# A change to a kernel

A Trainium2 kernel in raw Bass. Each change is traced through the code before it is run; then its result is given, and at the end why.

## The inputs

From the reference program:

~~~python
D_MODEL = 1024
BATCH = 1
SEQ = 1024
DEPTH = 1
HEAD_DIM = 64
D_A = D_MODEL // 4
D_B = 3 * D_MODEL // 8
D_C = 3 * D_MODEL // 8
D_MIX = D_A + D_B + D_C
N_HEADS_A = D_A // HEAD_DIM
N_BLOCKS_B = D_B // HEAD_DIM
N_HEADS_C = D_C // HEAD_DIM
CHUNK = 128
CONV_B = 4
LRU_C = 8.0
LORA_W = 64
LORA_A = 64
LORA_G = 128
D_FF = 2816
CONV_FF = 3
N_MOD = 6
EPS = 1e-6
LN_EPS = 1e-5
GN_EPS = 64e-5
P_A = 2 * D_A
P_B = 2 * D_B
P_C = 3 * D_C + LORA_W + LORA_A + LORA_G
P_IN = P_A + P_B + P_C
_first_inputs = first_inputs
_narrow_inputs = first_inputs
CHUNK_2 = 64
D_MIX_2 = D_MODEL
S5_WIDTH = D_MIX_2 // 2
S5_GROUP = 16
S5_GROUPS = S5_WIDTH // S5_GROUP
S5_STATE = 64
S5_DT_MIN = 0.001
S5_DT_MAX = 0.1
RET_WIDTH = D_MIX_2 - S5_WIDTH
RET_HEADS = 4
RET_DV = RET_WIDTH // RET_HEADS
RET_DK = RET_DV // 2
D_IN = S5_WIDTH + 2 * RET_HEADS * RET_DK + 2 * RET_WIDTH
CONV_W = 3
ROPE_BASE = 10000.0
DEEPNORM_ALPHA = (2.0 * DEPTH) ** 0.25
DEEPNORM_BETA = (8.0 * DEPTH) ** -0.25
def setup_inputs(seed=0):
    out = dict(first_inputs(seed))
    for name, value in second_inputs(seed + 1).items():
        if name != "x":
            out[name + "_2"] = value
    return out
def setup_inputs(seed=0):
    import zlib
    import numpy as np
    out = dict(_drawn_inputs(seed))
    spreads = {}
    factors = {'rwkv_k_k': 2.694, 's5_lambda_re_2': 3.237, 's5_glu_b_2': 8.0, 's5_out_gain_2': 4.303}
    for name, (base, spread) in spreads.items():
        noise = np.random.default_rng([zlib.crc32(name.encode()), seed]).standard_normal(out[name].shape)
        drawn = base * np.exp(spread * noise) if base else spread * noise
        out[name] = __import__('jax').numpy.asarray(drawn.astype(out[name].dtype))
    for name, factor in factors.items():
        out[name] = (out[name] * factor).astype(out[name].dtype)
    return out
~~~

## The kernel

This version passes the check below. Parts that the changes do not touch are left out, as marked.

~~~python
from contextlib import ExitStack
import numpy as np
# ... lines 3 to 8 stand in the diff
P = 128
D = 1024
S = 1024
DT = D // P
FF = 2816
FT = FF // P
HD = 64
EPS = 1e-6
# ... lines 17 to 20 left out
CH = 128
NC = S // CH
# ... lines 23 to 33 left out
COL = {}
_at = 0
for _name, _n in VECTORS:
    COL[_name] = _at
    _at += _n
NVEC = _at
# ... lines 40 to 89 left out
def build(nc, a):
    with ExitStack() as ctx:
        sems, counts = {}, {}
        def E(name):
            if name not in sems:
                sems[name] = ctx.enter_context(nc.semaphore(name))
            return sems[name]
        def sb(name, shape, dt=F32):
            return ctx.enter_context(nc.sbuf_tensor(name, shape, dt))
        W = sb("work", [P, 48, S])
        par = sb("par", [P, NVEC])
        cst = sb("cst", [P, NCONST])
        sm = sb("small", [P, 320])
# ... lines 103 to 107 left out
        PT = [ctx.enter_context(nc.psum_tensor(f"pt{i}", [P, S], F32)) for i in range(4)]
        def w(slot):
            return W[:, slot, :]
        def col(name, i=0, n=1):
            return par[:, COL[name] + i:COL[name] + i + n]
        def const(name):
            at, n = CONST[name]
            return cst[:, at:at + n]
        def small(at, n=1):
            return sm[:, at:at + n]
        def bank(b):
            return PT[b // 2][:, (b % 2) * 512:(b % 2) * 512 + 512]
        MOD, G1, G2, OMM, CLRU, NCLRU, OMKA, EPSC, PMID, PEND, STAT = 0, 48, 56, 64, 76, 80, 84, 88, 92, 116, 140
        X, H = 0, 8
        U, V, XR, G, T, RR, KK, VV = 16, 18, 20, 23, 26, 29, 32, 35
        RING = 38
        NRING = 4
        MODRING = 44
        XWA, XG, RSTD, CB = 46, 47, 47, 37
        Z, B, GG, BV = 8, 11, (14, 15, 18), 19
        T1, T2, T3, T4, T5 = 22, 26, 27, 28, 44
        CA, CB_, CC, CD = (22, 26, 27), (28, 46, 47), (40, 42, 43), (44, 45, 41)
        Y1 = (16, 17, 23, 24, 25, 11, 12, 13)
        plan, place, ordinal = [], {}, {}
# ... lines 132 to 137 left out
        def pt(name):
            return PT[place[name] % 4]
# ... lines 140 to 199 left out
        def did(eng, ins, name):
            counts[name] = counts.get(name, 0) + 1
            ins.then_inc(E(name), 1)
            eng.wait_ge(E(name), counts[name])
            return counts[name]
        def filled(eng, name):
            eng.wait_ge(E("pt_filled"), place[name] + 1)
# ... lines 207 to 219 left out
        for name, src, n in [("vA", a["w_v"], 2)] + [
                (nm, a["w_in"][j], 1) for nm, j in
                [("uA0", 0), ("uA1", 1)] + [(f"xr{i}", 4 + i) for i in range(3)] + [(f"yg{i}", 7 + i) for i in range(3)]
                + [(f"c{j}", 10 + j) for j in C_ORDER]]:
# ... lines 224 to 227 left out
        def ring_wait(pe, name):
            slot = ring_at[name] % NRING
            n = sum(1 for o, _, _ in ring[:ring_ord[name] + 1] if ring_at[o] % NRING == slot)
            pe.wait_ge(E(f"ring{slot}"), 16 * n)
        def stats_matmuls(pe, name, src, n, weights, ready, per=1):
            src = [src + k for k in range(n)] if isinstance(src, int) else src
            claim(pe, name)
            for k in range(n):
                if ready:
                    pe.wait_ge(E(ready[0]), ready[1] + per * (k + 1))
                for h in range(2):
                    ins = pe.matmul(pt(name)[:, h * 512:h * 512 + 512], weights, w(src[k])[:, h * 512:h * 512 + 512],
                                    start=(k == 0), stop=(k == n - 1), skip_group_check=True)
            ins.then_inc(E("pt_filled"), 1)
        def linear(pe, name, weights, rhs_slots, wait=None):
# ... lines 243 to 287 left out
        def core_pool(pool):
# ... lines 289 to 292 left out
            for c in range(NC):
                tt = slice(c * CH, (c + 1) * CH)
                for i in range(3):
# ... lines 296 to 298 left out
                    for h in range(2):
                        rows = slice(64 * h, 64 * h + 64)
                        dst = w(CD[i])[rows, 512:1024].rearrange("p (x n) -> p x n", x=2)[:, :, h * P:h * P + P]
                        did(pool, pool.tensor_copy(dst, both(B, i, 21, tt)[rows]), "bk_padded")
        def core_act(act):
            act.wait_ge(E("core_zeroed"), 9)
            for c in range(NC):
# ... lines 306 to 316 left out
                for i in range(3):
                    act.wait_ge(E("zu_done"), 3 * c + i + 1)
                    for h in range(2):
                        dst = w(CD[i])[:, h * 256:h * 256 + 256].rearrange("p (x n) -> p x n", x=2)[:, :, h * 64:h * 64 + 64]
# ... lines 321 to 325 left out
        def core_dve(dve):
            def V_(ins, name="dve_step"):
                return did(dve, ins, name)
# ... lines 329 to 334 left out
            for c in range(NC):
                tt = slice(c * CH, (c + 1) * CH)
                for h in range(2):
                    for i in range(3):
                        q = 3 * c + i
                        src = bank_t(i) if h == 0 else bank_x(i)
# ... lines 341 to 374 left out
        def core_pe(pe):
            pe.wait_ge(E("pt_emptied_dve"), ordinal["bon2"])
            pe.wait_ge(E("core_zeroed"), 9)
            for c in range(NC):
# ... lines 379 to 385 left out
                for h in range(2):
                    for i in range(3):
                        q = 3 * c + i
                        dst = bank_t(i) if h == 0 else bank_x(i)
# ... lines 390 to 460 left out
            pe.wait_ge(E("o_kept"), 3 * NC)
            pe.wait_ge(E("state_new"), 3 * NC)
        def after_core_sp(sp):
# ... lines 464 to 472 stand in the diff
                stats_matmuls(pe, f"gv{i}", RR + i, 1, const("block_mean"), ("gn_squares", i))
            pe.wait_ge(E("wo_in"), 16 * 8)
            pe.wait_ge(E("y_c"), 3)
# ... lines 476 to 483 stand in the diff
        def rms_act(act, squares, wait_x, k_rstd):
            for k in range(8):
                act.wait_ge(E(wait_x[0]), wait_x[1] + k + 1)
                did(act, act.activation(w(squares[k]), w(X + k), ACT.Square), "squares")
            act.wait_ge(E("rstd_recip"), k_rstd)
            did(act, act.activation(w(RSTD), w(RSTD), ACT.Sqrt), "rstd_sqrt")
        def after_core_act(act):
            for i in range(3):
                act.wait_ge(E("pt_emptied_dve"), ordinal[f"gm{i}"])
                did(act, act.activation(w(RR + i), w(Z + i), ACT.Square), "gn_squares")
                act.wait_ge(E("gn_recip"), i + 1)
                did(act, act.activation(w(RR + i), w(RR + i), ACT.Sqrt), "gn_sqrt")
# ... lines 496 to 502 stand in the diff
            def V_(ins, name="dve_step"):
                return did(dve, ins, name)
            for i in range(3):
                dve.wait_ge(E("o_kept"), 3 * (NC - 1) + i + 1)
                filled(dve, f"gm{i}")
                V_(dve.tensor_tensor(w(Z + i), w(Z + i), pt(f"gm{i}")[:, :], ALU.subtract), "pt_emptied_dve")
                filled(dve, f"gv{i}")
                V_(dve.tensor_scalar(w(RR + i), pt(f"gv{i}")[:, :], GN_EPS, None, ALU.add), "pt_emptied_dve")
                V_(dve.reciprocal(w(RR + i), w(RR + i)), "gn_recip")
                dve.wait_ge(E("gn_sqrt"), i + 1)
                V_(dve.scalar_tensor_tensor(w(Z + i), w(Z + i), col("rwkv_ln_w", i), w(RR + i), ALU.mult, ALU.mult))
                V_(dve.scalar_tensor_tensor(w(Z + i), w(Z + i), col("rwkv_ln_b", i), w(BV + i), ALU.add, ALU.add))
                V_(dve.tensor_tensor(w(B + i), w(Z + i), w(GG[i]), ALU.mult), "y_c")
            for m in range(8):
# ... lines 517 to 523 stand in the diff
            filled(dve, name)
            did(dve, dve.tensor_scalar(w(RSTD), pt(name)[:, :], 1.0 / D, EPS, ALU.mult, ALU.add), "pt_emptied_dve")
            did(dve, dve.reciprocal(w(RSTD), w(RSTD)), "rstd_recip")
# ... lines 527 to 584 stand in the diff
                down(j, False)
        def ffn_act(act, t, cw, cb):
# ... lines 587 to 617 stand in the diff
                for u in range(2):
                    m = j * 2 + u
                    x = W[:, bass.ds(m + X, 1), :].rearrange("p a n -> p (a n)")
                    dve.wait_ge(E("ffn_down_filled"), m + (1 + 8 * t))
                    if alpha is None:
                        ins = dve.scalar_tensor_tensor(x, PT[u][:, :], gain(m), x, ALU.mult, ALU.add)
                    else:
                        ins = dve.scalar_tensor_tensor(x, x, alpha, PT[u][:, :], ALU.mult, ALU.add)
                    ins.then_inc(E("ffn_out"), 1)
        UST, COS_, SIN_, BR, BRS = 8, 12, 13, 14, 15
        Q2, K2, CLS, TMP, V2, GATE, VW = 16, 18, 24, 25, 26, 30, 34
# ... lines 629 to 633 left out
        PWR = flat20[:, 2288:2576].rearrange("p (j g) -> p j g", j=9)
        PWI = flat20[:, 2576:2864].rearrange("p (j g) -> p j g", j=9)
# ... lines 636 to 652 left out
        def mixer2_sp(sp):
            sp.wait_ge(E("ffn_out"), 8)
            for n, it in enumerate(ring2):
                if n >= 2:
                    sp.wait_ge(E("pt_filled"), place["b2" + ring2[n - 2]] + 1)
                sp.dma_start(w(RING2 + n % 2), a["w_in_2"][PROJ2[it]]).then_inc(E(f"ring2_{n % 2}"), 16)
                if n == 1:
                    sp.dma_start(w(23)[:, 512:640], a["s5_cols"]).then_inc(E("s5_in"), 16)
                    sp.dma_start(W[:, 40:42, :], a["s5_bc"]).then_inc(E("s5_in"), 16)
                    sp.dma_start(NROW, a["n_row"]).then_inc(E("s5_in"), 16)
                    sp.dma_start(W[:, VW:VW + 4, :], a["w_v_2"]).then_inc(E("v2_in"), 16)
                if it == "q0":
                    for q in range(4):
                        sp.wait_ge(E("pt_emptied_act"), ordinal[f"b2u{q}"])
# ... lines 667 to 675 left out
            sp.wait_ge(E("pt_filled"), place["yy3"] + 1)
            sp.dma_start(W[:, GLUW:GLUW + 2, :], a["w_glu"]).then_inc(E("glu_in"), 16)
            sp.dma_start(W[:, CLS:CLS + 2, :], a["rope"]).then_inc(E("rope_in"), 16)
            sp.dma_start(w(RETC)[:, 0:768], a["ret"]).then_inc(E("ret_in"), 16)
            sp.wait_ge(E("pt_filled"), place["ro3"] + 1)
# ... lines 681 to 688 stand in the diff
            sp.wait_ge(E("out"), 128)
        def mixer2_pool(pool):
            def G_(ins, name="pool_step"):
                return did(pool, ins, name)
            pool.wait_ge(E("ffn_out"), 8)
# ... lines 694 to 698 left out
            for q in range(4):
# ... lines 700 to 708 left out
                def view(slot):
                    return w(slot).rearrange("p (g j c) -> p g j c", g=8, j=8)
                if q > 0:
                    pool.wait_ge(E("pt_filled"), place[f"brs{q - 1}"] + 1)
                    pool.wait_ge(E("s5_demod"), q)
                for dst, m1, m2, op, sem in ((BR, QR, QI, ALU.add, "br_ready"), (BRS, QI, QR, ALU.subtract, "brs_ready")):
                    G_(pool.tensor_tensor(view(dst), bc(B1), pw(m1, True), ALU.mult))
                    G_(pool.tensor_tensor(view(TMP), bc(B2), pw(m2, True), ALU.mult))
                    G_(pool.tensor_tensor(view(dst), view(dst), view(TMP), op), sem)
# ... lines 718 to 732 stand in the diff
            xs = range(X, X + 8)
            ringn = [0]
            def proj2(it):
# ... lines 736 to 739 left out
            def per_group(name, fn):
# ... lines 741 to 743 left out
                ins.then_inc(E("pt_filled"), 1)
            def s5_step(step, q):
# ... lines 746 to 762 left out
                if step == "B":
                    pe.wait_ge(E("u_back"), 128)
                    pe.wait_ge(E("pt_emptied_act"), ordinal[f"brs{q}"])
# ... lines 766 to 802 left out
            for i in range(2):
# ... lines 804 to 824 left out
                pe.wait_ge(E("pt_emptied_dve"), ordinal[f"sc{2 * i + 1}"])
                pe.wait_ge(E("qx_ready"), i + 1)
                for st in range(8):
# ... lines 828 to 830 left out
                    for hh in range(2):
# ... lines 832 to 844 left out
                        else:
                            if hh == 0:
                                ins.then_inc(E("pt_filled"), 2)
                            else:
                                ins.then_inc(E("pt_filled"), 1)
            for h in range(4):
                pe.wait_ge(E("pt_emptied_act"), ordinal[f"ro{h}"])
# ... lines 852 to 854 left out
            pe.wait_ge(E("y_ret"), 4)
# ... lines 856 to 858 left out
            for t, sq, base in ((1, range(26, 34), 24), (2, range(H, H + 8), 32)):
                if t == 1:
                    pe.wait_ge(E("pt_emptied_dve"), ordinal["p7"])
                else:
                    pe.wait_ge(E("ffn_out"), 16)
# ... lines 864 to 871 stand in the diff
            TWO_PI = 6.283185
            ys = a["y_scratch"].rearrange("(g c) (s n) -> s c g n", c=16, s=8)
# ... lines 874 to 881 stand in the diff
                A_(w(SIN_), w(SIN_), ACT.Sin, "s5_tables", scale=TWO_PI)
                A_(w(COS_), w(COS_), ACT.Sin, "s5_tables", scale=TWO_PI)
            for it in ORDER2:
                if not isinstance(it, str):
                    step, q = it
                    if step == "A":
                        tables(q)
                        if q > 0:
                            act.wait_ge(E("pt_emptied_dve"), ordinal[f"xs{q - 1}"])
# ... lines 891 to 923 left out
            for i in range(2):
                filled(act, f"kt{i}")
                src = pt(f"kt{i}")[:, :].rearrange("p (s h n) -> p s h n", s=8, h=2)
                for j in range(2):
# ... lines 928 to 934 stand in the diff
                A_(w(SCS[h]), pt(f"ro{h}")[:, :], ACT.Copy, "pt_emptied_act")
            for h in range(4):
                act.wait_ge(E("pt_emptied_dve"), ordinal[f"rm{h}"])
# ... lines 938 to 940 left out
            for t, sq in ((1, range(26, 34)), (2, range(H, H + 8))):
                for k in range(8):
                    act.wait_ge(E("centered"), 8 * (t - 1) + k + 1)
                    A_(w(sq[k]), w(X + k), ACT.Square, "squares")
                act.wait_ge(E("rstd_recip"), 3 + t)
                A_(w(RSTD), w(RSTD), ACT.Sqrt, "rstd_sqrt")
# ... lines 947 to 952 stand in the diff
            def V_(ins, name="dve_step"):
                return did(dve, ins, name)
            c = s5c
# ... lines 956 to 968 left out
            tmp = w(TMP)[:, 0:288].rearrange("p (j g) -> p j g", j=9)
# ... lines 970 to 1033 left out
                    V_(dve.tensor_tensor(w(TP), w(TP), pt(f"tp{q}")[:, :], ALU.add), "pt_emptied_dve")
# ... lines 1035 to 1040 left out
                    V_(dve.tensor_tensor(w(GS), pt(f"xx{q}")[:, :], w(COS_), ALU.mult), "pt_emptied_dve")
                    filled(dve, f"xs{q}")
                    V_(dve.tensor_tensor(w(BRS), pt(f"xs{q}")[:, :], w(SIN_), ALU.mult), "pt_emptied_dve")
# ... lines 1044 to 1061 left out
                V_(dve.tensor_tensor(w(44), pt(f"swap{i}")[:, :], w(CLS + 1), ALU.mult), "pt_emptied_dve")
# ... lines 1063 to 1084 left out
            for i in range(2):
# ... lines 1086 to 1091 left out
                for n in range(16):
# ... lines 1093 to 1097 left out
                    for hh in range(2):
                        rows, cols = slice(64 * hh, 64 * hh + 64), hh * P
# ... lines 1100 to 1107 left out
                V_(dve.tensor_copy(c(TA), c(TB_)), "pt_emptied_dve")
# ... lines 1109 to 1113 left out
                V_(dve.tensor_scalar(w(KP + h), pt(f"rv{h}")[:, :], 1.0 / P, LN_EPS, ALU.mult, ALU.add), "pt_emptied_dve")
# ... lines 1115 to 1117 left out
                V_(dve.tensor_tensor(w(GATE + h), w(GATE + h), w(SCS[h]), ALU.mult), "y_ret")
            for m in range(8):
                filled(dve, f"p{m}")
                V_(dve.scalar_tensor_tensor(w(X + m), w(X + m), ALPHA, pt(f"p{m}")[:, :], ALU.mult, ALU.add), "pt_emptied_dve")
            for t in (1, 2):
                filled(dve, f"lm{t}")
                V_(dve.tensor_scalar(w(RSTD), pt(f"lm{t}")[:, :], 1.0 / D, None, ALU.mult), "pt_emptied_dve")
                for k in range(8):
                    V_(dve.tensor_tensor(w(X + k), w(X + k), w(RSTD), ALU.subtract), "centered")
                filled(dve, f"lv{t}")
                V_(dve.tensor_scalar(w(RSTD), pt(f"lv{t}")[:, :], 1.0 / D, LN_EPS, ALU.mult, ALU.add), "pt_emptied_dve")
                V_(dve.reciprocal(w(RSTD), w(RSTD)), "rstd_recip")
                dve.wait_ge(E("rstd_sqrt"), 3 + t)
# ... lines 1131 to 1137 stand in the diff
        def _(sp):
            sp.dma_start(w(CB), a["c_rows"]).then_inc(E("c_in"), 16)
            sp.dma_start(par[:, :], a["vectors"]).then_inc(E("par_in"), 16)
            sp.dma_start(cst[:, :], a["const"]).then_inc(E("par_in"), 16)
            sp.dma_start(W[:, X:X + 8, :], a["xT"]).then_inc(E("x_in"), 16)
            for q in range(4):
                sp.dma_start(W[:, 16 + 4 * q:20 + 4 * q, :], a["w_mod"][:, 4 * q:4 * q + 4, :]).then_inc(E(f"mod_in{q}"), 16)
            sp.dma_start(bs[:, :, :], a["sgu_bias"]).then_inc(E("sgu_in"), 16)
            for r, (name, src, n) in enumerate(ring):
                at = ring_at[name]
                for pn, (other, _, m) in enumerate(ring[:r]):
                    if any((ring_at[other] + i) % NRING == (at + j) % NRING for i in range(m) for j in range(n)) \
# ... lines 1150 to 1152 left out
                        last = "vA1" if other == "vA" else other
                        sp.wait_ge(E("pt_filled"), place[last] + 1)
                sp.dma_start(W[:, wslot(name):wslot(name) + n, :], src).then_inc(E(f"ring{at % NRING}"), 16)
# ... lines 1156 to 1159 left out
                if r == 2:
                    sp.wait_ge(E("mod_head"), 16)
                    sp.dma_start(w(T)[:, 0:512], a["sgu_w"]).then_inc(E("sgu_in"), 16)
                    sp.dma_start(w(T + 1)[:, 0:512], a["sgu_ln"]).then_inc(E("sgu_in"), 16)
# ... lines 1164 to 1166 left out
        def _(pool):
            for m in range(16, 48):
                if m == 16:
                    pool.wait_ge(E("mod_head"), 16)
                if m >= 18:
# ... lines 1172 to 1178 stand in the diff
            stats_matmuls(pe, "ss1", H, 8, const("ones"), ("squares", 0))
            for g in range(2):
                claim(pe, f"vA{g}")
# ... lines 1182 to 1190 left out
                ins.then_inc(E("pt_filled"), 1)
# ... lines 1192 to 1196 left out
            for i in range(2):
                for hh in range(2):
# ... lines 1199 to 1208 left out
                    ins.then_inc(E("pt_filled"), 1)
            for i in range(3):
                proj(f"yg{i}")
                for g, nm in enumerate(("ra", "ix")):
                    linear(pe, f"{nm}{i}", lambda k, g=g, i=i: lru_w[:, g, i, :], [XR + i],
                           lambda i=i: (pe.wait_ge(E("pt_emptied_dve"), ordinal[f"xr{i}"]), pe.wait_ge(E("sgu_in"), 64)))
# ... lines 1215 to 1228 left out
        def _(act):
# ... lines 1230 to 1234 left out
            act.wait_ge(E("rstd_recip"), 1)
            did(act, act.activation(w(RSTD), w(RSTD), ACT.Sqrt), "rstd_sqrt")
            for k in range(8):
                act.wait_ge(E("h_scaled"), k + 1)
# ... lines 1239 to 1245 left out
            for i in range(3):
                filled(act, f"xr{i}")
                did(act, act.activation(w(XR + i), pt(f"xr{i}")[:, :], ACT.Identity, bias=col("lru_conv_b", i),
                                        scale=col("lru_conv_w", 9 + i)), "xr_first")
                if i == 0:
                    act.wait_ge(E("v_var"), 1)
                    did(act, act.activation(small(STAT + 8, 8), small(STAT + 8, 8), ACT.Sqrt), "v_sqrt")
# ... lines 1253 to 1259 stand in the diff
                if i > 0:
                    act.wait_ge(E("y_b"), i)
                filled(act, f"ra{i}")
                emptied(act, act.activation(w(T), pt(f"ra{i}")[:, :], ACT.Sigmoid, bias=col("lru_b_a", i)), f"ra{i}", "act")
# ... lines 1264 to 1271 stand in the diff
            dst = {9: XWA, 10: XG}
            for j in range(9):
                dst[j] = RR + j
            for n, j in enumerate(C_ORDER):
# ... lines 1276 to 1281 left out
                if j == 0:
                    act.wait_ge(E("pt_emptied_dve"), ordinal["c10"])
                    did(act, act.activation(w(XWA)[0:64], w(XWA)[0:64], ACT.Tanh), "lora_in_ready")
                    did(act, act.activation(w(XG), w(XG), ACT.Sigmoid), "lora_in_ready")
            for i in range(3):
                if i > 0:
                    act.wait_ge(E("pt_emptied_dve"), ordinal[f"bon{i - 1}"])
                filled(act, f"lw{i}")
                emptied(act, act.activation(w(T1), pt(f"lw{i}")[:, :], ACT.Sigmoid, bias=col("rwkv_w0", i)), f"lw{i}", "act")
                filled(act, f"la{i}")
                emptied(act, act.activation(w(T2), pt(f"la{i}")[:, :], ACT.Sigmoid, bias=col("rwkv_a0", i)), f"la{i}", "act")
# ... lines 1293 to 1300 stand in the diff
                act.wait_ge(E("z_ready"), i + 1)
                did(act, act.activation(w(T1), w(T3), ACT.Exp), "p_pos")
                did(act, act.activation(w(T4), w(T3), ACT.Exp, scale=-1.0), "p_neg")
# ... lines 1304 to 1308 left out
        def _(dve):
            def V_(ins, name="dve_step"):
                return did(dve, ins, name)
# ... lines 1312 to 1317 left out
            V_(dve.tensor_tensor(small(MOD, 16), small(MOD, 16), col("b_mod", 0, 16), ALU.add))
# ... lines 1319 to 1327 left out
            dve.wait_ge(E("rstd_sqrt"), 1)
            for k in range(8):
                V_(dve.scalar_tensor_tensor(w(H + k), w(X + k), small(G1 + k), w(RSTD), ALU.mult, ALU.mult), "h_scaled")
# ... lines 1331 to 1341 left out
            dve.wait_ge(E("pt_emptied_act"), 2)
# ... lines 1343 to 1363 left out
            for i in range(2):
                for hh in range(2):
                    nm = f"mx{i}{hh}"
                    rows = slice(64 * hh, 64 * hh + 64)
                    filled(dve, nm)
                    if hh == 0:
                        dve.wait_ge(E("pt_emptied_act"), 4)
# ... lines 1371 to 1377 stand in the diff
                    dve.wait_ge(E("lam_ln"), 1)
                    V_(dve.tensor_tensor(small(NCLRU, 3), small(NCLRU, 3), small(CLRU, 3), ALU.add))
                    V_(dve.tensor_scalar(small(CLRU, 3), small(NCLRU, 3), -LRU_C, None, ALU.mult))
# ... lines 1381 to 1389 left out
            dst = {9: XWA, 10: XG}
            for j in range(9):
                dst[j] = RR + j
            for n, j in enumerate(C_ORDER):
                dve.wait_ge(E("c_first"), n + 1)
                d = w(dst[j])
                V_(dve.scalar_tensor_tensor(d[:, 1:], pt(f"c{j}")[:, :S - 1], col("rwkv_mu", j), d[:, 1:], ALU.mult, ALU.add),
# ... lines 1397 to 1403 stand in the diff
                dve.wait_ge(E("pt_emptied_act"), ordinal[f"lw{i}"])
                V_(dve.tensor_scalar(w(T1), w(T1), -float(np.exp(-0.5)), None, ALU.mult))
                one = const("ones")
# ... lines 1407 to 1415 left out
                V_(dve.tensor_scalar(w(T1), pt(f"kks{i}")[:, :], 1e-24, None, ALU.max), "pt_emptied_dve")
# ... lines 1417 to 1430 left out
                V_(dve.tensor_tensor(w(BV + i), pt(f"bon{i}")[:, :], v, ALU.mult), "pt_emptied_dve")
# ... lines 1432 to 1434 left out
def second_arrays(g, tiles, spread):
# ... lines 1436 to 1438 left out
    def rows(v):
# ... lines 1440 to 1442 left out
    cols = np.concatenate([rows(g["s5_lambda_re_2"][0]), rows(g["s5_lambda_im_2"][0]), spread(g["s5_log_step_2"][0]),
# ... lines 1444 to 1446 left out
    up = g["ffn_w_up_2"][0]
# ... lines 1448 to 1451 left out
        "w_up_2": np.stack([tiles(up[:, :FF]), tiles(up[:, FF:])], 2).reshape(FT, P, 2, D),
        "w_down_2": tiles(g["ffn_w_down_2"][0]),
    }
def kernel(**inputs):
# ... lines 1456 to 1475 left out
    w_up = g["ffn_w_up"][0]
    w_up = np.stack([tiles(w_up[:, :FF]), tiles(w_up[:, FF:])], 2).reshape(FT, P, 2, D)
# ... lines 1478 to 1501 left out
~~~

## The check

Each version is built for the chip and then run in the instruction-level simulator with its race detector on. The run must end, and the outputs must be finite and agree with the reference within bounds. A version can fail by a data race, a semaphore race, a deadlock, NaN or inf, wrong values, a read of memory that it has not written, or a refusal by the build. The simulator fills memory that was never written with NaN and refuses most reads of bytes that still belong to an earlier tile. The race detector takes semaphore waits and drains, with what follows from them, as order. Queue order serves between TensorE's matmuls and transposes, except in the row-tile case below; on another engine it does not order a compute instruction's write after an earlier compute instruction's read, whatever the distance. It also counts as data races, when nothing orders them, two engines on one PSUM bank and 32-partition quadrant, reads included; two matmuls from different row tiles of one tiling mode into one bank and quadrant; and two Pool instructions in which different Q7 cores both read or both write the same 16 partitions, the cores being counted from each operand's start partition. A wait on an engine's compute instruction covers its earlier compute instructions. Most reads of SBUF or PSUM bytes last written under another tensor's name are refused, padding included.

## Change 1, to the kernel above

~~~diff
--- before.py
+++ after.py
@@ -3,6 +3,7 @@
 import concourse.bass as bass
 from concourse import mybir
 F32 = mybir.dt.float32
+BF16 = mybir.dt.bfloat16
 I32 = mybir.dt.int32
 ALU = mybir.AluOpType
 ACT = mybir.ActivationFunctionType
@@ -464,9 +465,8 @@
             sp.wait_ge(E("chunk_done"), 3 * NC)
             for m in range(8):
                 sp.dma_start(w(32 + m), a["w_out"][m]).then_inc(E("wo_in"), 16)
-            sp.wait_ge(E("pt_filled"), place["ss2"] + 1)
-            sp.wait_ge(E("h2_ready"), 8)
-            ffn_sp(sp, 0, a["w_up"], a["w_down"])
+            sp.wait_ge(E("state_new"), 3 * NC)
+            ffn_sp(sp, 0, a["w_up"], a["w_down"], lambda: sp.wait_ge(E("pt_filled"), place["o7"] + 1))
         def after_core_pe(pe):
             for i in range(3):
                 stats_matmuls(pe, f"gm{i}", Z + i, 1, const("block_mean"), None)
@@ -476,8 +476,7 @@
             for m in range(8):
                 linear(pe, f"o{m}", lambda k, m=m: w(32 + m)[:, k * P:(k + 1) * P], Y1)
             stats_matmuls(pe, "ss2", SQ2, 8, const("ones"), ("squares", 8))
-            pe.wait_ge(E("h2_ready"), 8)
-            ffn_pe(pe, 0, range(H, H + 8))
+            ffn_pe(pe, 0)
             pe.wait_ge(E("ffn_out"), 8)
             stats_matmuls(pe, "ssf", H, 8, const("ones"), ("squares", 16))
         SQ2 = (26, 27, 28, 29, 30, 31, 18, 19)
@@ -496,7 +495,7 @@
             rms_act(act, SQ2, ("pt_emptied_dve", ordinal["o0"] - 1), 2)
             for k in range(8):
                 act.wait_ge(E("h_scaled"), 8 + k + 1)
-                did(act, act.activation(w(H + k), w(H + k), ACT.Identity, bias=small(MOD + 24 + k)), "h2_ready")
+                did(act, act.activation(hi(H + k), w(SQ2[k]), ACT.Identity, bias=small(MOD + 24 + k)), "h2_hi")
             ffn_act(act, 0, "ffn_conv_w", "ffn_conv_b")
             rms_act(act, range(H, H + 8), ("ffn_out", 0), 3)
         def after_core_dve(dve):
@@ -517,7 +516,18 @@
                 filled(dve, f"o{m}")
                 V_(dve.scalar_tensor_tensor(w(X + m), pt(f"o{m}")[:, :], small(MOD + 16 + m), w(X + m), ALU.mult, ALU.add),
                    "pt_emptied_dve")
-            rms_dve(dve, "ss2", 2, lambda k: small(G2 + k), H, "h_scaled")
+            filled(dve, "ss2")
+            V_(dve.tensor_scalar(w(RSTD), pt("ss2")[:, :], 1.0 / D, EPS, ALU.mult, ALU.add), "pt_emptied_dve")
+            V_(dve.reciprocal(w(RSTD), w(RSTD)), "rstd_recip")
+            dve.wait_ge(E("rstd_sqrt"), 2)
+            for k in range(9):
+                if k < 8:
+                    V_(dve.scalar_tensor_tensor(w(SQ2[k]), w(X + k), small(G2 + k), w(RSTD), ALU.mult, ALU.mult),
+                       "h_scaled")
+                if k > 0:
+                    dve.wait_ge(E("h2_hi"), k)
+                    V_(dve.scalar_tensor_tensor(lo(H + k - 1), w(SQ2[k - 1]), small(MOD + 24 + k - 1), hi(H + k - 1),
+                                                ALU.add, ALU.subtract), "ffn_rhs_split")
             ffn_dve(dve, 0, "ffn_conv_w", lambda m: sm[:, bass.ds(m + (MOD + 40), 1)], None)
             rms_dve(dve, "ssf", 3, lambda k: col("norm_final", k), X, "x2")
         def rms_dve(dve, name, n, gain, dst, sem):
@@ -527,58 +537,103 @@
             dve.wait_ge(E("rstd_sqrt"), n)
             for k in range(8):
                 did(dve, dve.scalar_tensor_tensor(w(dst + k), w(X + k), gain(k), w(RSTD), ALU.mult, ALU.mult), sem)
-        UPW = (38, 40)
-        DNW = (42, 45)
-        HID = 16
-        def dn_weights(u):
-            return W[:, DNW[u]:DNW[u] + 3, :].rearrange("p a n -> p (a n)")[:, 0:FT * P]
-        def ffn_sp(sp, t, up, down):
-            def load(i, u):
-                sp.dma_start(W[:, UPW[u]:UPW[u] + 2, :], up[i]).then_inc(E(f"ffn_up_in{u}"), 16)
-            def load_down(m, u):
-                sp.dma_start(dn_weights(u), down[m]).then_inc(E(f"ffn_down_in{u}"), 16)
-            for u in range(2):
-                load(u, u)
-            for u in range(2):
-                load_down(u, u)
-            with sp.Fori(1, FT // 2) as j:
+        UPRAW, UPW = 41, (43, 45)
+        DNRAW, DNW = (38, 8), (41, 44)
+        HID, HTMP = 16, 47
+        def halves(slot, n=1):
+            return W[:, slot:slot + n, :].rearrange("p a n -> p (a n)").bitcast(BF16)
+        def hi(slot):
+            return halves(slot)[:, 0:S]
+        def lo(slot):
+            return halves(slot)[:, S:2 * S]
+        def hidden_halves(i):
+            v = W[:, bass.ds(i + HID, 1), :].rearrange("p a n -> p (a n)").bitcast(BF16)
+            return v[:, 0:S], v[:, S:2 * S]
+        def split_products(pe, out, weights_hi, weights_lo, x, cols, first, last):
+            pe.matmul(out, weights_hi, hi(x)[:, cols], start=first, stop=False)
+            pe.matmul(out, weights_hi, lo(x)[:, cols], start=False, stop=False)
+            return pe.matmul(out, weights_lo, hi(x)[:, cols], start=False, stop=last)
+        def ffn_sp(sp, t, up, down, down_free):
+            def load_down(m):
+                sp.dma_start(W[:, DNRAW[m % 2]:DNRAW[m % 2] + 3, :].rearrange("p a n -> p (a n)")[:, 0:FT * P],
+                             down[m]).then_inc(E(f"ffn_down_in{m % 2}"), 16)
+            for g in range(2):
+                sp.dma_start(w(UPRAW + g), up[0, :, g, :]).then_inc(E(f"ffn_up_in{g}"), 16)
+            for g in range(2):
+                sp.wait_ge(E("ffn_up_split"), g + 1 + 2 * FT * t)
+                sp.dma_start(w(UPRAW + g), up[1, :, g, :]).then_inc(E(f"ffn_up_in{g}"), 16)
+            down_free()
+            load_down(0)
+            with sp.Fori(2, FT) as i:
+                for g in range(2):
+                    sp.wait_ge(E("ffn_up_split"), i * 2 + (g - 1 + 2 * FT * t))
+                    sp.dma_start(w(UPRAW + g), up[bass.ds(i, 1)].rearrange("a p g n -> (a p) g n")[:, g, :])\
+                        .then_inc(E(f"ffn_up_in{g}"), 16)
+            sp.wait_ge(E("ffn_val_filled"), FT * (t + 1))
+            load_down(1)
+            for m in range(2, 8):
+                sp.wait_ge(E("ffn_down_split"), m - 1 + 8 * t)
+                load_down(m)
+        def ffn_pool(pool, t):
+            def up(j, first):
                 for u in range(2):
-                    sp.wait_ge(E("ffn_val_filled"), j * 2 + (u - 1 + FT * t))
-                    sp.dma_start(W[:, UPW[u]:UPW[u] + 2, :],
-                                 up[bass.ds(j * 2 + u, 1)].rearrange("a p g n -> (a p) g n")).then_inc(E(f"ffn_up_in{u}"), 16)
-            for m in range(2, 8):
-                sp.wait_ge(E("ffn_down_filled"), m - 1 + 8 * t)
-                load_down(m, m % 2)
-        def ffn_pe(pe, t, rhs):
+                    for g in range(2):
+                        if g == 0 and not first:
+                            pool.wait_ge(E("ffn_val_filled"), j * 2 + (u - 1 + FT * t))
+                        pool.wait_ge(E(f"ffn_up_in{g}"), j * 32 + (16 * (u + 1) + 16 * FT * t))
+                        pool.tensor_copy(hi(UPW[u] + g), w(UPRAW + g)).then_inc(E("ffn_up_hi"), 1)
+                        pool.wait_ge(E("ffn_up_hi"), j * 4 + (2 * u + g + 1 + 2 * FT * t))
+                        pool.tensor_tensor(lo(UPW[u] + g), w(UPRAW + g), hi(UPW[u] + g), ALU.subtract)\
+                            .then_inc(E("ffn_up_split"), 1)
+            up(0, True)
+            with pool.Fori(1, FT // 2) as j:
+                up(j, False)
+            pool.wait_ge(E("ffn_up_split"), 2 * FT * (t + 1))
+            for m in range(8):
+                if m < 2:
+                    pool.wait_ge(E("ffn_val_filled"), FT * (t + 1) - 1 + m)
+                else:
+                    pool.wait_ge(E("ffn_down_filled"), m - 1 + 8 * t)
+                pool.wait_ge(E(f"ffn_down_in{m % 2}"), 16 * (m // 2 + 1) + 64 * t)
+                raw = W[:, DNRAW[m % 2]:DNRAW[m % 2] + 3, :].rearrange("p a n -> p (a n)")[:, 0:FT * P]
+                both_halves = halves(DNW[m % 2], 3)
+                did(pool, pool.tensor_copy(both_halves[:, 0:FT * P], raw), "pool_step")
+                did(pool, pool.tensor_tensor(both_halves[:, FT * P:2 * FT * P], raw, both_halves[:, 0:FT * P],
+                                             ALU.subtract), "ffn_down_split")
+        def ffn_pe(pe, t):
             for e in ("dve", "act"):
                 pe.wait_ge(E(f"pt_emptied_{e}"), counts_before[t][e])
             def up(j, first):
                 for u in range(2):
                     for g in range(2):
-                        if g == 0:
-                            pe.wait_ge(E(f"ffn_up_in{u}"), j * 16 + (16 + 16 * (FT // 2) * t))
-                            if not first:
-                                pe.wait_ge(E("ffn_hidden"), j * 2 + (u - 1 + FT * t))
+                        pe.wait_ge(E("ffn_up_split"), j * 4 + (2 * u + g + 1 + 2 * FT * t))
+                        if g == 0 and not first:
+                            pe.wait_ge(E("ffn_product"), j * 2 + (u - 1 + FT * t))
                         for h in range(2):
-                            for k, s in enumerate(rhs):
-                                ins = pe.matmul(PT[2 * u + g][:, h * 512:h * 512 + 512],
-                                                W[:, UPW[u] + g, k * P:(k + 1) * P], w(s)[:, h * 512:h * 512 + 512],
-                                                start=(k == 0), stop=(k == 7))
+                            for k in range(8):
+                                if first and u == 0 and g == 0 and h == 0:
+                                    pe.wait_ge(E("ffn_rhs_split"), 8 * t + k + 1)
+                                cols = slice(k * P, (k + 1) * P)
+                                ins = split_products(pe, PT[2 * u + g][:, h * 512:h * 512 + 512],
+                                                     hi(UPW[u] + g)[:, cols], lo(UPW[u] + g)[:, cols], H + k,
+                                                     slice(h * 512, h * 512 + 512), k == 0, k == 7)
                         ins.then_inc(E("ffn_gate_filled" if g == 0 else "ffn_val_filled"), 1)
             up(0, True)
             with pe.Fori(1, FT // 2) as j:
                 up(j, False)
             def down(j, first):
                 for u in range(2):
-                    pe.wait_ge(E(f"ffn_down_in{u}"), j * 16 + (16 + 64 * t))
+                    pe.wait_ge(E("ffn_down_split"), j * 2 + (u + 1 + 8 * t))
                     if not first:
                         pe.wait_ge(E("ffn_out"), j * 2 + (u - 1 + 8 * t))
+                    weights = halves(DNW[u], 3)
                     for h in range(2):
                         for f in range(FT):
                             if first and u == 0 and h == 0 and f in (0, FT - 1):
                                 pe.wait_ge(E("ffn_hidden"), (FT - 1 if f == 0 else FT) + FT * t)
-                            ins = pe.matmul(PT[u][:, h * 512:h * 512 + 512], dn_weights(u)[:, f * P:(f + 1) * P],
-                                            w(HID + f)[:, h * 512:h * 512 + 512], start=(f == 0), stop=(f == FT - 1))
+                            ins = split_products(pe, PT[u][:, h * 512:h * 512 + 512], weights[:, f * P:(f + 1) * P],
+                                                 weights[:, (FT + f) * P:(FT + f + 1) * P], HID + f,
+                                                 slice(h * 512, h * 512 + 512), f == 0, f == FT - 1)
                     ins.then_inc(E("ffn_down_filled"), 1)
             down(0, True)
             with pe.Fori(1, 4) as j:
@@ -587,31 +642,37 @@
             def body(j):
                 for u in range(2):
                     i = j * 2 + u
-                    hid = W[:, bass.ds(i + HID, 1), :].rearrange("p a n -> p (a n)")
+                    tmp = w(HTMP)
+                    act.wait_ge(E("ffn_hidden"), i + FT * t)
                     act.wait_ge(E("par_in"), 32)
                     act.wait_ge(E("ffn_gate_filled"), i + (1 + FT * t))
-                    act.activation(hid, PT[2 * u][:, :], ACT.Identity, bias=par[:, bass.ds(i + COL[cb], 1)],
+                    act.activation(tmp, PT[2 * u][:, :], ACT.Identity, bias=par[:, bass.ds(i + COL[cb], 1)],
                                    scale=par[:, bass.ds(i + (COL[cw] + 2 * FT), 1)]).then_inc(E("ffn_tap"), 1)
+                    act.wait_ge(E("ffn_conv"), i + (1 + FT * t))
+                    act.activation(tmp, tmp, ACT.Silu).then_inc(E("ffn_silu"), 1)
                     act.wait_ge(E("par_in"), 32)
-                    act.wait_ge(E("ffn_conv"), i + (1 + FT * t))
-                    act.activation(hid, hid, ACT.Silu).then_inc(E("ffn_silu"), 1)
+                    act.wait_ge(E("ffn_product"), i + (1 + FT * t))
+                    act.activation(hidden_halves(i)[0], tmp, ACT.Copy).then_inc(E("ffn_hidden_hi"), 1)
             with act.Fori(0, FT // 2) as j:
                 body(j)
         def ffn_dve(dve, t, cw, gain, alpha):
             def body(j):
                 for u in range(2):
                     i = j * 2 + u
-                    hid = W[:, bass.ds(i + HID, 1), :].rearrange("p a n -> p (a n)")
+                    tmp = w(HTMP)
                     g = PT[2 * u]
                     dve.wait_ge(E("ffn_tap"), i + (1 + FT * t))
-                    dve.scalar_tensor_tensor(hid[:, 1:], g[:, :S - 1], par[:, bass.ds(i + (COL[cw] + FT), 1)], hid[:, 1:],
+                    dve.scalar_tensor_tensor(tmp[:, 1:], g[:, :S - 1], par[:, bass.ds(i + (COL[cw] + FT), 1)], tmp[:, 1:],
                                              ALU.mult, ALU.add).then_inc(E("ffn_conv1"), 1)
                     dve.wait_ge(E("ffn_conv1"), i + (1 + FT * t))
-                    dve.scalar_tensor_tensor(hid[:, 2:], g[:, :S - 2], par[:, bass.ds(i + COL[cw], 1)], hid[:, 2:],
+                    dve.scalar_tensor_tensor(tmp[:, 2:], g[:, :S - 2], par[:, bass.ds(i + COL[cw], 1)], tmp[:, 2:],
                                              ALU.mult, ALU.add).then_inc(E("ffn_conv"), 1)
                     dve.wait_ge(E("ffn_silu"), i + (1 + FT * t))
                     dve.wait_ge(E("ffn_val_filled"), i + (1 + FT * t))
-                    dve.tensor_tensor(hid, hid, PT[2 * u + 1][:, :], ALU.mult).then_inc(E("ffn_hidden"), 1)
+                    dve.tensor_tensor(tmp, tmp, PT[2 * u + 1][:, :], ALU.mult).then_inc(E("ffn_product"), 1)
+                    dve.wait_ge(E("ffn_hidden_hi"), i + (1 + FT * t))
+                    h_hi, h_lo = hidden_halves(i)
+                    dve.tensor_tensor(h_lo, tmp, h_hi, ALU.subtract).then_inc(E("ffn_hidden"), 1)
             with dve.Fori(0, FT // 2) as j:
                 body(j)
             with dve.Fori(0, 4) as j:
@@ -681,8 +742,8 @@
             sp.wait_ge(E("rotated"), 4)
             for m in range(8):
                 sp.dma_start(w(WO2[m]), a["w_out_2"][m]).then_inc(E("wo2_in"), 16)
-            sp.wait_ge(E("x3_ready"), 8)
-            ffn_sp(sp, 1, a["w_up_2"], a["w_down_2"])
+            sp.wait_ge(E("y_ret"), 4)
+            ffn_sp(sp, 1, a["w_up_2"], a["w_down_2"], lambda: None)
             for k in range(8):
                 sp.wait_ge(E("x4_ready"), k + 1)
                 sp.dma_start(a["out"][:, k, :], w(X + k)).then_inc(E("out"), 16)
@@ -718,15 +779,15 @@
                 if q > 0:
                     pool.wait_ge(E("pt_filled"), place[f"tp{q - 1}"] + 1)
                 bp = BPAD[:, 112:1136].rearrange("p (g n) -> p g n", n=P)[:, :, 0:16]
-                G_(pool.tensor_copy(bp, view(BR)[:, :, 7, :]), "bpad_ready")
+                G_(pool.tensor_copy(bp, view(BR)[:, :, 7, :]), "pool_step")
                 if q > 0:
                     pool.wait_ge(E("pt_filled"), place[f"yy{q - 1}"] + 1)
                 for j0, dst, m1, m2, op, sem in ((1, CL[:, :, 1:9, :], PWR, PWI, ALU.add, "cl_ready"),
-                                                 (1, view(CLS), PWI, PWR, ALU.subtract, "cls_ready")):
+                                                 (1, view(CLS), PWI, PWR, ALU.subtract, "pool_step")):
                     x, y = (C1, C2) if op == ALU.add else (C2, C1)
                     G_(pool.tensor_tensor(dst, bc(x), pw(PWR, False, j0), ALU.mult))
                     G_(pool.tensor_tensor(view(TMP), bc(y), pw(PWI, False, j0), ALU.mult))
-                    G_(pool.tensor_tensor(dst, dst, view(TMP), op), "cl_part")
+                    G_(pool.tensor_tensor(dst, dst, view(TMP), op), "pool_step")
                 G_(pool.tensor_copy(CL[:, :, 0, :], C1[:, gs, :]), "cl_ready")
         def mixer2_pe(pe):
             pe.wait_ge(E("x2"), 8)
@@ -864,8 +925,7 @@
                 stats_matmuls(pe, f"lm{t}", X, 8, const("ones"), None)
                 stats_matmuls(pe, f"lv{t}", sq, 8, const("ones"), ("squares", base))
                 if t == 1:
-                    pe.wait_ge(E("x3_ready"), 8)
-                    ffn_pe(pe, 1, xs)
+                    ffn_pe(pe, 1)
         def mixer2_act(act):
             def A_(dst, src, func, name, **kw):
                 return did(act, act.activation(dst, src, func, **kw), name)
@@ -874,8 +934,8 @@
             act.wait_ge(E("s5_in"), 48)
             A_(s5c(DTC), s5c(DTC), ACT.Exp, "s5_dt")
             act.wait_ge(E("s5_power_args"), 1)
-            A_(PWR, PWR, ACT.Sin, "s5_power_trig", scale=TWO_PI)
-            A_(PWI, PWI, ACT.Sin, "s5_power_trig", scale=TWO_PI)
+            A_(PWR, PWR, ACT.Sin, "act_step", scale=TWO_PI)
+            A_(PWI, PWI, ACT.Sin, "act_step", scale=TWO_PI)
             A_(w(TMP)[:, 0:288], w(TMP)[:, 0:288], ACT.Exp, "s5_power_mag")
             def tables(q):
                 act.wait_ge(E("s5_table_args"), q + 1)
@@ -928,7 +988,7 @@
                     for hh in range(2):
                         dst = w(KZ[2 * i + j]).rearrange("p (s h n) -> p s h n", s=8, h=2)[:, :, hh, :]
                         last = i * 2 + hh
-                        A_(dst, src[:, :, hh, :], ACT.Copy, "pt_emptied_act" if j * hh else "kz_part",
+                        A_(dst, src[:, :, hh, :], ACT.Copy, "pt_emptied_act" if j * hh else "act_step",
                            scale=const("ret_zeta")[:, 4 * j + last:4 * j + last + 1])
             for h in range(4):
                 filled(act, f"ro{h}")
@@ -947,6 +1007,8 @@
                 for k in range(8):
                     act.wait_ge(E("ln_scaled"), 8 * (t - 1) + k + 1)
                     A_(w(X + k), w(X + k), ACT.Identity, f"x{2 + t}_ready", bias=col(f"ln{t}_b_2", k))
+                    if t == 1:
+                        A_(hi(H + k), w(X + k), ACT.Copy, "x3_hi")
                 if t == 1:
                     ffn_act(act, 1, "ffn_conv_w_2", "ffn_conv_b_2")
         def mixer2_dve(dve):
@@ -1131,7 +1193,12 @@
                 for k in range(8):
                     V_(dve.scalar_tensor_tensor(w(X + k), w(X + k), col(f"ln{t}_g_2", k), w(RSTD), ALU.mult, ALU.mult),
                        "ln_scaled")
+                    if t == 1 and k > 0:
+                        dve.wait_ge(E("x3_hi"), k)
+                        V_(dve.tensor_tensor(lo(H + k - 1), w(X + k - 1), hi(H + k - 1), ALU.subtract), "ffn_rhs_split")
                 if t == 1:
+                    dve.wait_ge(E("x3_hi"), 8)
+                    V_(dve.tensor_tensor(lo(H + 7), w(X + 7), hi(H + 7), ALU.subtract), "ffn_rhs_split")
                     ffn_dve(dve, 1, "ffn_conv_w_2", None, ALPHA)
         block = ctx.enter_context(nc.Block())
         @block.sync
@@ -1172,7 +1239,11 @@
                     pool.wait_ge(E("mod_tail"), m - 17)
                 pool.dma_start(w(MODRING + m % 2), a["w_mod"][:, m, :]).then_inc(E(f"modring{m % 2}"), 16)
             core_pool(pool)
+            pool.wait_ge(E("state_new"), 3 * NC)
+            ffn_pool(pool, 0)
             mixer2_pool(pool)
+            pool.wait_ge(E("y_ret"), 4)
+            ffn_pool(pool, 1)
         @block.tensor
         def _(pe):
             pe.wait_ge(E("par_in"), 32)
@@ -1253,7 +1324,7 @@
             for i in range(3):
                 if i == 0:
                     act.wait_ge(E("lam_abs"), 1)
-                    did(act, act.activation(small(CLRU, 3), small(CLRU, 3), ACT.Exp, scale=-1.0), "lam_exp")
+                    did(act, act.activation(small(CLRU, 3), small(CLRU, 3), ACT.Exp, scale=-1.0), "act_step")
                     did(act, act.activation(small(CLRU, 3), small(CLRU, 3), ACT.Ln, bias=1.0), "lam_ln")
                 filled(act, f"yg{i}")
                 emptied(act, act.activation(w(G + i), pt(f"yg{i}")[:, :], ACT.Gelu_apprx_tanh), f"yg{i}", "act")
@@ -1264,8 +1335,8 @@
                 filled(act, f"ix{i}")
                 emptied(act, act.activation(w(T + 1), pt(f"ix{i}")[:, :], ACT.Sigmoid, bias=col("lru_b_x", i)), f"ix{i}", "act")
                 act.wait_ge(E("clru"), 1)
-                did(act, act.activation(w(T + 2), w(T), ACT.Tanh, scale=small(NCLRU + i)), "lru_tanh")
-                did(act, act.activation(w(T), w(T), ACT.Exp, scale=small(CLRU + i)), "lru_a")
+                did(act, act.activation(w(T + 2), w(T), ACT.Tanh, scale=small(NCLRU + i)), "act_step")
+                did(act, act.activation(w(T), w(T), ACT.Exp, scale=small(CLRU + i)), "act_step")
                 did(act, act.activation(w(30), w(T), ACT.Square), "lru_a2")
                 act.wait_ge(E("lru_gap"), i + 1)
                 did(act, act.activation(w(T + 2), w(T + 2), ACT.Sqrt), "lru_root")
@@ -1293,8 +1364,8 @@
                 filled(act, f"lg{i}")
                 emptied(act, act.activation(w(GG[i]), pt(f"lg{i}")[:, :], ACT.Copy), f"lg{i}", "act")
                 act.wait_ge(E("decay_logs"), i + 1)
-                did(act, act.activation(small(PMID + 8 * i, 8), small(PMID + 8 * i, 8), ACT.Exp), "p_mid")
-                did(act, act.activation(w(T4), w(T4), ACT.Exp), "p_prev")
+                did(act, act.activation(small(PMID + 8 * i, 8), small(PMID + 8 * i, 8), ACT.Exp), "act_step")
+                did(act, act.activation(w(T4), w(T4), ACT.Exp), "act_step")
                 did(act, act.activation(w(T1), w(T5), ACT.Square), "kk_squares")
                 act.wait_ge(E("kk_recip"), i + 1)
                 did(act, act.activation(w(T1), w(T1), ACT.Sqrt), "kk_norm")
@@ -1371,7 +1442,7 @@
                     V_(dve.tensor_tensor(w(T + 2)[rows].rearrange("p (c t) -> p c t", t=P),
                                          pt(nm)[rows].rearrange("p (c t) -> p c t", t=P),
                                          bs[rows, i, :].unsqueeze(1).to_broadcast([64, 8, P]), ALU.add), "pt_emptied_dve")
-                    V_(dve.tensor_tensor(w(U + i)[rows], w(U + i)[rows], w(T + 2)[rows], ALU.mult), "y_a")
+                    V_(dve.tensor_tensor(w(U + i)[rows], w(U + i)[rows], w(T + 2)[rows], ALU.mult), "dve_step")
                     mod_tail(1)
             for i in range(3):
                 if i == 0:
@@ -1397,7 +1468,7 @@
                    "pt_emptied_dve")
                 mod_tail(2)
             mod_tail(32)
-            V_(dve.tensor_tensor(small(MOD + 16, 32), small(MOD + 16, 32), col("b_mod", 16, 32), ALU.add), "mod_done")
+            V_(dve.tensor_tensor(small(MOD + 16, 32), small(MOD + 16, 32), col("b_mod", 16, 32), ALU.add), "dve_step")
             V_(dve.scalar_tensor_tensor(small(G2, 8), small(MOD + 32, 8), 1.0, col("norm_ffn", 0, 8), ALU.add, ALU.mult))
             for i in range(3):
                 r, k, v = w(RR + i), w(KK + i), w(VV + i)
~~~

### Trace

1. Hunks in order.
 - Top: a `BF16` name.
 - `after_core_sp`: FFN weight loading waits `state_new` instead of `ss2`/`h2_ready`, with a callback waiting for `o7`.
 - `after_core_pe`: drops `h2_ready`.
 - `after_core_act`: writes bf16 `hi(H+k)` from `SQ2[k]`, counted by `h2_hi`.
 - `after_core_dve`: scales into `SQ2`, writes `lo(H+k)`, counts `ffn_rhs_split`.
 - FFN body: `UPRAW` 41-42, `UPW` 43-44/45-46, `DNRAW` 38-40/8-10, `DNW` 41-43/44-46, `HID` 16-37, `HTMP` 47; new `ffn_pool`, three matmuls per product.
 - Act and DVE FFN loops: work in slot 47, then store hi and lo halves.
 - `mixer2_sp`: waits `y_ret` and passes an empty callback.
 - Several semaphore names merge into `pool_step`, `act_step`, `dve_step`.
 - `mixer2_pe/act/dve`: `x3_hi` and `ffn_rhs_split` for the second FFN.
 - Pool block: calls `ffn_pool` twice.

2. Split of the first FFN's input. DVE waits `filled(dve, "ss2")`, so PE has read the squares in `SQ2` before `w(SQ2[k])` is overwritten. ACT waits `h_scaled` at 8+k+1 before writing `hi(H+k)`; DVE waits `h2_hi` at k before `lo(H+k-1)`. For k=0 DVE only scales; for k=1 it scales, waits 1, and splits slot 8; at k=8 it waits 8 and splits slot 15. ACT always has its input one trip earlier, so no cycle forms. Slots 11-13, read by the output projection through `Y1`, are free because `ss2` is issued after `o7` on PE and matmuls complete in order. PE waits `ffn_rhs_split` at 8t+k+1 before its first use of each k.

3. Up weights. Do reloads of `UPRAW` overrun the pool? SP for i=2, g=0 waits `ffn_up_split` at 3, which is the split of block 1, g=0, the last reader of that slot; for i=21, g=1 it waits 42, block 20's second split. Pool for j=1, u=0 waits `ffn_val_filled` at 1, so block 0 has left `UPW[0]`; `ffn_up_in0` at 48 is the third load. At j=10, u=1 it waits 20 and 352, the 22nd load. The subtraction waits `ffn_up_hi` for its own hi copy. PE's wait for j=1, u=0, g=0 is 5, the fifth split. These counts match.

4. Hidden blocks. ACT waits `ffn_hidden` at i before rewriting slot 47, so DVE's previous subtraction is done. `ffn_tap`, `ffn_conv1`, `ffn_conv`, `ffn_silu`, `ffn_product` and `ffn_hidden_hi` chain the rest of the block at i+1. PE reuses `PT[2u]` after `ffn_product` at i-1, and that product follows both conv reads. Slot 47 is also `RSTD`; its last read is the DVE scaling at k=7, ahead of the `ffn_rhs_split` that PE's first gate needs. This holds.

5. Down weights among themselves. Pool m=0 waits `ffn_val_filled` at 21, so `UPW[0]` (43-44) is free and only block 21 in 45-46 remains; it writes 41-43. For m=1 it waits 22, then writes 44-46. For m=2..7 it waits `ffn_down_filled` at m-1, when PE has released the same `DNW` pair. SP's `load_down(1)` into slots 8-10 waits `ffn_val_filled` at 22, so PE has finished with `hi`/`lo` of H there. `load_down(0)` into 38-40 waits `o7`, the last reader of `w(38)` and `w(39)`. Reloads wait `ffn_down_split` at m-1, the split of m-2.

6. Who else uses slots 8-10 during the down phase? `DNRAW[1] = 8` covers flat elements 0 to 2815 of slots 8-10: all of 8 and 9 and 768 columns of 10. They receive m=1, 3, 5 and 7. After `ffn_act(act, 0, ...)`, ACT runs the unchanged line `rms_act(act, range(H, H + 8), ("ffn_out", 0), 3)`, and H is 8. Its loop is `act.wait_ge(E(wait_x[0]), wait_x[1] + k + 1)` followed by a Square into `w(squares[k])`. For k=0 the wait is `ffn_out` at 1 and the write is slot 8; for k=1 it is 2 and slot 9; for k=2, 3 and slot 10.

7. Does any line order that against the weights? `ffn_out` at 1 follows `ffn_down_filled` at 1, which needs `ffn_down_split` at 1 only. Pool's read of raw m=1 is not behind that count. Further on, raw m=3 is read by Pool only after `ffn_down_filled` at 2. `load_down(7)` waits `ffn_down_split` at 6, which waits `ffn_down_filled` at 4 through m=5. None of these SP or Pool waits names `squares`, and ACT has no wait on `ffn_down_split` or `ffn_down_in1`. So the Square into slot 8 is unordered with the DMA writes of m=3, 5, 7 and with Pool's reads. The former kernel kept down weights in 42-47, away from H.

8. Consequence. If ACT writes first, a later weight load replaces the square that `ssf` is to read; PE's `pe.wait_ge(E("ffn_out"), 8)` does not restore it. If it lands between load and split, squares become weights. Values would be wrong too, but the unordered accesses are met first.

9. Second FFN. Its following squares into H wait `centered` at 9 or more, and `lm2` comes after `ffn_out` at 16, so all eight splits are past; the collision is confined to t=0. Whether slots 38-46 are free at `y_ret`, and in the core at `state_new`, rests partly on left-out lines.

10. Operands and renames. Each matmul pairs two bf16 operands into fp32 PSUM, and Pool touches only SBUF. The Trainium skill bars GpSimd from PSUM, and no new Pool line has such an operand. Renamed semaphores have no remaining printed wait under the old name; left-out waits cannot be judged.

11. Weighing. The certain fault on the printed lines is slots 8-10: ACT's final-norm squares against SP's loads and Pool's splits of the odd down tiles. No earlier deadlock or illegal operand was found. The forecast is a data race, with wrong values behind it.

Verdict before the run: it fails with a data race (chance of passing: 4 in 100).

### Result

The version failed with a data race.

~~~text
RaceCondition: Single-core race (core 0)
WRITE(work) without proper synchronization with prior op WRITE(work) that updates ffn_down_in1 to 32, but this WRITE only waited on ffn_down_in1 >= 0. The prior op is SDMA packets on HWDGE queue of SP (qSPDynamicHW) engines 0,1,2,3,4,5,6,7,8,9,10,11,12,13,14,15 (#89 on engine 0).
Prior Instruction I-150 :  SP DMACopy wait:S[ffn_down_split]>=2 out=[dt.float32@work_set+8192:[[49152, 128], [1, 2816]]] in=[dt.float32@in_w_down_set+1081344:[[2816, 128], [1, 2816]]] queue=qSPDynamicHW mode=Copy oob_is_err=True cce_op=AluOpType.bypass single_packet=False ant_dge_precooked=True  update:S[ffn_down_in1]+=16
Current Instruction I-7765 : ACT Activation wait:S[ffn_out]>=1 out=[dt.float32@work_set+8192:[[49152, 128], [1, 1024]]] in=[dt.float32@work_set:[[49152, 128], [1, 1024]], 0, 1, 0] func=ActivationFunctionType.Square  update:S[squares]++1
~~~

## Trying a fix

Steps 6 and 7 found this: `work_set+8192` is slot 8, `ffn_down_in1` at 32 is tile m=3, loaded after `ffn_down_split` 2, and ACT's Square holds only `ffn_out` 1. The cure tried here has ACT await all eight splits; slots 11-15 alone cannot hold eight squares.

~~~diff
--- before.py
+++ after.py
@@ -498,4 +498,5 @@
                 did(act, act.activation(hi(H + k), w(SQ2[k]), ACT.Identity, bias=small(MOD + 24 + k)), "h2_hi")
             ffn_act(act, 0, "ffn_conv_w", "ffn_conv_b")
+            act.wait_ge(E("ffn_down_split"), 8)
             rms_act(act, range(H, H + 8), ("ffn_out", 0), 3)
         def after_core_dve(dve):
~~~

The eighth split follows Pool's waits for every odd load and its own reads of slots 8-10, so the squares come after both. No cycle forms: that split needs `ffn_down_filled` 6, which rests on PE, DVE, Pool and SP's loads, while ACT's hidden work is already past. The count 8 is the first FFN's total. The remaining risk is a hidden second fault, likely in the early loads at `state_new` or `y_ret`, where left-out slot numbers decide. Chance of passing: 77 in 100.

The patched version passed the check.

The pass bears out the forecast; the patched version was not run on a chip. The new wait cures the fault: its count covers each down load of the first FFN into slots 8 to 10 and Pool's last read of them there. It gives up an overlap, since the squares can no longer run beside the early down tiles, slots 11 to 15 included, although no raw down tile uses those five. The printed lines show no second place to mend.

## Why change 1 failed

The deciding rule comes from the code and the message: a compute instruction's write to bytes that a DMA or another engine has written or read needs waits or drains, with what follows from them, that cover those earlier writes and reads. Before the change no down tile shared bytes with the squares, so `ffn_out`, which also comes after PE's use of H, was enough.

A chip would likely be harmed: tile 3 can land early, and the square can overwrite it before Pool reads it (not run).

The trace in hindsight. The trace's forecast was right. Steps 6 and 7 decided it and hold.

Besides the loads that step 7 lists, the load of m=1 is unordered with the slot 8 square, since `ffn_out` at 1 does not imply `ffn_down_split` at 2.

In step 5, `o7` reads only `w(39)`; the last reader of `w(38)` is `o6`, which the wait for `o7` covers too.

The wrong values of step 8, which the run did not reach, would follow from the same overlap and go with it in the patched version.

That version also passed with the early loads of step 9 and the renamed semaphores of step 10 in place, so the check met no fault in either, though the left-out lines behind them stay unseen.

To carry over. When a change moves a staging buffer onto slots that another phase writes, check that waits, direct or through other engines, order each of those writes against every load and read of the staged tiles on the same bytes. Here `ffn_out` at 1 did not order the slot 8 square against the odd tiles up to 7.
